# A transformer trunk with gated recurrence, forget-gate attention and gated feed-forward layers

A Trainium2 kernel in Tile, and a series of changes to it. Each change is traced through the code, then its result is given.

Activations stay in SBUF as columns of tokens, and most projections split their weights into a high and a low part and accumulate the products in PSUM banks of 512 fp32 columns. Many operands are streamed or stored with the two token halves interleaved, through helpers such as `by_tokens`, `to_tokens` and `turned`. Per-head work is written as generators (`hgrn`, `attend`), which `tick` advances between weight pieces so that it overlaps the projections. In `hgrn` each head builds a two-plane score tile `st` from a diagonal product, copies from PSUM and predicated copies per level. Data dependences order the engines; `held` and `tied` only add edges that shape the schedule.

## The inputs

The reference program's inputs, by name, type and shape:

~~~text
x: float32 [1, 256, 2048]
mix_norm: float32 [2, 2048]
ab_w_in: float32 [1, 2048, 6144]
ab_sp_w: float32 [1, 8, 128, 128]
ab_sp_b: float32 [1, 8, 128]
ab_v_norm: float32 [1, 1024]
hgrn_gamma: float32 [3, 1024]
hgrn_o_norm: float32 [1, 128]
ab_w_out: float32 [1, 2048, 2048]
c_w_in: float32 [1, 2048, 8208]
c_b_f: float32 [1, 16]
c_q_norm: float32 [1, 128]
c_k_norm: float32 [1, 128]
c_w_out: float32 [1, 2048, 2048]
ffn_norm: float32 [2, 2048]
ffn_w_up: float32 [2, 2048, 11264]
ffn_conv_w: float32 [2, 3, 11264]
ffn_conv_b: float32 [2, 11264]
ffn_w_down: float32 [2, 5632, 2048]
~~~

## The kernel

This version passes the check below. Parts that the changes do not touch are left out, as marked.

~~~python
import math
from contextlib import ExitStack
import concourse.bass as bass
import concourse.tile as tile
from concourse import mybir
from concourse._compat import with_exitstack
F32 = mybir.dt.float32
F32R = mybir.dt.float32r
U16 = mybir.dt.uint16
AF = mybir.ActivationFunctionType
ALU = mybir.AluOpType
AX = mybir.AxisListType
P = 128
S = 256
D = 2048
KT = D // P
NH = 8
CH = 16
HID = 5632
HT = HID // P
STEPS = ((3, 1), (3, 1), (3, 2), (2, 0))
BLK = 32
LAG = 6
FORGET = 4
PAIR = 5
WAIT = 4
PACE = 4
EPS = 1e-6
WARM = 8
SQUARES = (3, 3, 2, 2, 2, 2, 2)
FETCH = {0: (0, 1), 1: (1, 1), 2: (2, 2), 4: (4, 2), 6: (6, 2), 8: (8, 2), 10: (10, 2), 12: (12, 2), 14: (14, 2)}
LANE = 64
SMALL = 4
LEVELS = (64, 32, 16, 8, 4, 2, 1)
NL = len(LEVELS)
MCOLS = 2 * (NL + 1) * P
C_MIX, C_FFN, C_GAM = 0, 32, 64
C_ON, C_VN, C_QN, C_KN, C_BF = 88, 89, 97, 98, 99
C_CW = 100
C_CB = C_CW + 2 * 3 * 2 * HT
NPP = C_CB + 2 * 2 * HT
K_ID, K_TRI, K_CM, K_REV = 0, 128, 256, 384
NK = K_REV + P
LNEXP = "natural_log_exp_and_others"
TABLE = {AF.Ln: LNEXP, AF.Exp: LNEXP, AF.Sigmoid: "sigmoid_and_others",
         AF.Gelu: "gelu_and_others", AF.Silu: "silu_and_others"}
@with_exitstack
def tile_trunk(ctx: ExitStack, tc: tile.TileContext, x, pp_d, cst_d, mlev_d, msk_d,
               w_v, w_f, w_g, w_i, w_q, w_u, w_abo, w_cf, w_cqkv, w_cg, w_co, w_up, w_dn, spw_d, spb_d, out):
    nc = tc.nc
    V, SC, PE = nc.vector, nc.scalar, nc.tensor
    cp = ctx.enter_context(tc.tile_pool(name="cp", bufs=1))
    wp = ctx.enter_context(tc.tile_pool(name="wp", bufs=4))
    apool = ctx.enter_context(tc.tile_pool(name="ap", bufs=KT))
    tp = ctx.enter_context(tc.tile_pool(name="tp", bufs=2))
    pm = ctx.enter_context(tc.tile_pool(name="pm", bufs=4, space=bass.MemoryType.PSUM))
    count = [0]
    def nm(base):
        count[0] += 1
        return f"{base}_{count[0]}"
    xT = []
    xload = []
    for c0, n in ((0, 1), (1, 1), (2, 2), (4, 2), (6, 2), (8, 4), (12, 4)):
        t = cp.tile([P, n, S], F32, tag=f"x{c0}", name=f"x{c0}")
        xload.append((t, c0, n))
        xT += [t[:, i] for i in range(n)]
    part = {c0 + i: (t, i, c0 + n - 1) for t, c0, n in xload for i in range(n)}
    pp = cp.tile([P, -(-NPP // LANE) * LANE], F32, tag="pp", name="pp")
    cst = cp.tile([P, NK], F32, tag="cst", name="cst")
    ones = cp.tile([P, P], F32, tag="ones", name="ones")
    one1 = cp.tile([P, LANE], F32, tag="one1", name="one1")[:, 0:1]
    SC.dma_start(pp[:, 0:C_FFN], pp_d[:, 0:C_FFN])
    V.memset(ones, 1.0)
    V.memset(one1, 1.0)
    ident = cst[:, K_ID:K_ID + P]
    order = mybir.DependencyInfo(mybir.DependencyClass.NoSync, mybir.DependencyReason.DATA)
    epoch = {"set": None, "load": None, "ops": []}
    def act(out_, in_, func, **kw):
        name = TABLE.get(func)
        if name is not None and name != epoch["set"]:
            ld = SC.preload_act_table_set(name)
            for o in epoch["ops"]:
                tc.add_manual_dep(ld.ins, o.ins.name, order, reason="table order")
            epoch.update(set=name, load=ld, ops=[ld])
        r = SC.activation(out_, in_, func, **kw)
        if name is not None:
            tc.add_manual_dep(r.ins, epoch["load"].ins.name, order, reason="table order")
            epoch["ops"].append(r)
        return r
    def view(ap, off, *dims):
        return bass.AP(ap.tensor, ap.offset + off, [list(ap.ap[0])] + [list(d) for d in dims])
    def back(ap):
        return view(ap, P - 1, (-1, P))
    def turned(ap):
        return view(ap, 0, (1, 2), (2, P))
    def bank():
        return psum["pool"].tile([P, 512], F32, tag="px", name=nm("px"), bufs=psum["banks"])
    def banks(stack, n):
        psum.update(pool=stack.enter_context(tc.tile_pool(name=nm("px"), bufs=1, space=bass.MemoryType.PSUM)), banks=n)
        return psum["pool"]
# ... lines 101 to 103 left out
    def tick():
        steps[0] += 1
        while queue and len(flight) < depth[0]:
            flight.append(queue.pop(0))
        for g in list(flight):
            if next(g, flight) is flight:
                flight.remove(g)
    depth = [2]
    def start(g):
        if next(g, g) is not g:
            flight.append(g)
    warm = pm.tile([P, 512], F32, tag="pm", name="warm")
    for i in range(WARM):
        PE.matmul(warm[:, 0:P], ones, ones, start=True, stop=True)
    def drain():
        while flight or queue:
            tick()
    deep = {"pool": None, "turn": 0, "dma": None}
    def in_turn(r):
        if deep["dma"] is not None:
            tc.add_manual_dep(r.ins, deep["dma"].ins.name, order, reason="queue order")
        deep["dma"] = r
    def fetch_x(k):
        if k in FETCH:
            c0, n = FETCH[k]
            t, i, _ = part[c0]
            in_turn(nc.sync.dma_start(t[:, i:i + n], x[:, c0:c0 + n, :]))
    def three(n):
# ... lines 132 to 138 left out
        w = wpool.tile([P, n], F32, tag="w", name=nm("w"), bufs=nw)
        wh = pool.tile([P, n], F32R, tag="wh", name=nm("wh"), bufs=ns)
        wl = pool.tile([P, n], F32R, tag="wl", name=nm("wl"), bufs=ns)
        return w, wh, wl
    def apart(w, wh, wl, i=None):
        if i is None:
            w = w.rearrange("p (i b c) -> p i b c", i=2, b=2)
            wh, wl = (view(t, 0, (256, 2), (512, 2), (1, 256)) for t in (wh, wl))
        else:
            w = w[:, i * 512:(i + 1) * 512].rearrange("p (b c) -> p b c", b=2)
            wh, wl = (view(t, i * 256, (512, 2), (1, 256)) for t in (wh, wl))
        return halves(w, wh, wl)
    def halves(w, wh, wl):
        r = deep["wh"] = SC.activation(wh, w, AF.Copy)
        deep["wl"] = V.tensor_tensor(wl, w, wh.bitcast(F32), ALU.subtract)
        return r
    before = {}
    def in_order(what, r):
        if what in before:
            tc.add_manual_dep(r.ins, before[what].ins.name, order, reason="piece order")
        before[what] = r
    def weights(src, n, rows=None, parts=halves):
        w, wh, wl = three(n)
        in_order("w", nc.sync.dma_start(w if rows is None else w.rearrange("p (m c) -> p m c", m=rows), src))
        parts(w, wh, wl)
        for what in ("wh", "wl"):
            in_order(what, deep[what])
        return wh, wl
    def by_two(t, i):
        return view(t, i * 256, (1, 256), (512, 2))
    def to_two(ps):
        return view(ps, 0, (2, 256), (1, 2))
    def to_rows(ps):
        return view(ps, 0, (256, 2), (2, P), (1, 2))
    def cols2(ap):
        return ap.rearrange("p (b c) -> p b c", b=2)
    def cols4(ap):
        return ap.rearrange("p (a b c) -> p a b c", a=2, b=2)
    def of_two(ps):
        return view(ps, 0, (1, 2), (2, 256))
    def of_rows(ps):
        return view(ps, 0, (1, 2), (256, 2), (2, P))
    def by_rows(t, i):
        return view(t, i * P, (2 * P, 2), (1, P), (4 * P, 2))
    def project_first(wsrc, norm, then):
        ps = [[pm.tile([P, 512], F32, tag="pm", name=nm("pm")) for _ in range(2)] for _ in range(2)]
        def piece(k, c, g, wh, wl, ks, T):
            for i in ks:
                a = norm.a[k + i]
                for j, (o, t) in enumerate(((0, wh), (0, wl), (S, wh))):
                    deep["last"] = PE.matmul(to_two(ps[g][T]), a[:, o + T * P:o + (T + 1) * P], by_two(t, i),
                                             start=k + i + j == 0, stop=k + i == KT - 1 and j == 2)
# ... lines 191 to 241 left out
        deep["mm"] = deep["last"]
    def by_tokens(t, o):
        return view(t, o, (1, P), (P, 2))
    def to_tokens(ps):
        return view(ps, 0, (2, P), (1, 2))
    def of_tokens(ps, T):
        return view(ps, T, (2, P))
    def project(wsrc, acts, chunks=(8, 8), k0=0, run=2, parts=None):
        ps = pm.tile([P, 512], F32, tag="pm", name=nm("pm"))
        nk = sum(chunks)
        done = 0
        for c in chunks:
            lo = (k0 + done) * P
            if parts is None:
                tick()
            wh, wl = parts or weights(wsrc[:, lo:lo + c * P], c * P)
            for k1 in range(0, c, run):
                ks = range(k1, min(k1 + run, c))
                for t, os in ((wh, (0, S)), (wl, (0,))):
                    for k in ks:
                        for o in os:
                            deep["last"] = PE.matmul(to_tokens(ps), t[:, k * P:(k + 1) * P],
                                                     by_tokens(acts[done + k], o),
                                                     start=done + k + o == 0 and t is wh,
                                                     stop=t is wl and done + k == nk - 1)
            done += c
        return ps
    def project_tok(wsrc, norm, room=None):
        ps = [pm.tile([P, 512], F32, tag="pm", name=nm("pm")) for _ in range(2)]
# ... lines 271 to 289 left out
    def project_four(w4, acts, n, k0=0, ks=None, ps=None, more=False):
        begun = ps is not None
        ps = ps or [pm.tile([P, 512], F32, tag="pm", name=nm("pm")) for _ in range(2)]
        ks = ks or range(0, n, 2)
        for k in ks:
            tick()
            lo = (k0 + k) * P
            wh, wl = weights(w4[:, :, lo:lo + 2 * P].rearrange("m p c -> p m c"), 1024, 4)
            for T in range(2):
                for i in range(2):
                    a = acts(k + i) if callable(acts) else acts[k + i]
                    ah, al = a[:, T * P:(T + 1) * P], a[:, S + T * P:S + (T + 1) * P]
                    h, l = (by_rows(t, i) for t in (wh, wl))
                    PE.matmul(to_rows(ps[T]), ah, h, start=not begun and k + i == ks[0], stop=False)
                    PE.matmul(to_rows(ps[T]), ah, l, start=False, stop=False)
                    deep["mm"] = deep["last"] = PE.matmul(to_rows(ps[T]), al, h, start=False,
                                                          stop=not more and k + i == ks[-1] + 1)
        return ps
    def transposed(src, tmp, dst, queues=(nc.sync, nc.gpsimd)):
        blocks(src, tmp)
        moves(tmp, dst, queues)
    def blocks(src, tmp):
        for T in range(2):
            V.transpose(tmp.rearrange("p (b m i t) -> p b m i t", b=4, m=4, t=2)[:, :, :, :, T],
                        src(T).rearrange("p (m b j) -> p b m j", m=4, b=4))
    def moves(tmp, dst, queues=(nc.sync, nc.gpsimd), rows=range(4)):
        n = 2 * BLK
        for a in rows:
            for b in range(4):
                queues[(a + b) % len(queues)].dma_start(dst[BLK * b:BLK * (b + 1), :, a * n:(a + 1) * n],
                                  tmp[BLK * a:BLK * (a + 1), b * 4 * n:(b + 1) * 4 * n]
                                  .rearrange("p (m r) -> p m r", m=4))
    def split(dst, src, gain=None, eng=SC, turn=False):
        if turn:
            h, lo = (dst[:, i * S:(i + 1) * S].rearrange("p (t n) -> p t n", t=2) for i in range(2))
# ... lines 325 to 340 left out
    def held(r, last="wh"):
        tc.add_manual_dep(r.ins, deep[last].ins.name, order, reason="not before")
# ... lines 343 to 352 left out
    def rsq(dst, src, n):
        tag = "sq" if dst.shape[-1] == S else "rm"
        cols = dst.shape[-1] if dst.shape[-1] == S else LANE // math.prod(dst.shape[1:-1])
        m, t = (tp.tile(list(dst.shape[:-1]) + [max(cols, dst.shape[-1])], F32, tag=tag, name=nm(n_))
# ... lines 357 to 363 left out
    def sumsq(dst, src, sq):
        V.tensor_tensor(sq, src, src, ALU.mult)
        V.tensor_reduce(dst, sq.rearrange("p (h d) -> p h d", d=P), AX.X, ALU.add)
    class Norm:
        def __init__(self, col, turn=False):
            self.col = col
            self.turn = turn
            self.Rt = None
            self.a = [None] * KT
            self.acc = cp.tile([P, S], F32, tag="acc", name=nm("acc"), bufs=2)
            self.n = 0
        def feed_split(self, k, eng=SC):
            a = apool.tile([P, 512], F32R, tag="a", name=nm("a"), bufs=KT)
            split(a, xT[k], pp[:, self.col + k:self.col + k + 1], eng, self.turn)
            self.a[k] = a
        def feed_square(self, k, eng=None):
            if self.n == 0:
                r = SC.activation(self.acc, xT[k], AF.Square)
            else:
                sq = tp.tile([P, S], F32, tag="sq", name=nm("sq"))
                r = SC.activation(sq, xT[k], AF.Square)
            if "mm" not in deep:
                tc.add_manual_dep(r.ins, deep["hold"].ins.name, order, reason="not before")
# ... lines 387 to 389 left out
        def feed(self, k):
            self.feed_split(k)
            self.feed_square(k)
        def finish_tok(self):
            p2 = bank()
            for T in range(2):
                lhs = self.acc[:, T * P:(T + 1) * P] if not self.turn else view(self.acc, T, (2, P))
                r = PE.matmul(p2[:, 2 * T:2 * T + 2], lhs, ones[:, 0:2], start=True, stop=True)
                if "mm" in deep:
                    tc.add_manual_dep(r.ins, deep["mm"].ins.name, order, reason="not before")
            Rt = cp.tile([P, LANE], F32, tag="Rt", name=nm("Rt"), bufs=2)[:, 0:2]
# ... lines 401 to 426 left out
    def mixer_ab(norm):
        es = ExitStack()
        hp = es.enter_context(tc.tile_pool(name="hp", bufs=1))
        px = banks(es, 2)
        def quad(n):
            return hp.tile([P, 512], F32R, tag="two", name=nm(n), bufs=2 * NH)
        def keep(n):
            return hp.tile([P, S], F32, tag="mg" if n == "mg" else "lf", name=nm(n), bufs=NH)
        gv = []
        def finish():
            k = 0
            for n in SQUARES:
                for _ in range(n):
                    norm.feed_square(k)
                    k += 1
                yield
            yield
            yield from norm.finish_tok()
            bound()
        depth[0] = 4
        for g, ps in enumerate(project_first(w_v, norm, lambda: queue.append(finish()))):
            v = hp.tile([P, 2, 512], F32, tag="tok", name=nm("gv"), bufs=2)
# ... lines 449 to 452 left out
            else:
                last = ps
        A = norm.a
        def fetch_late(*args):
            r = SC.dma_start(*args)
            tc.add_manual_dep(r.ins, deep["hold"].ins.name, order, reason="queue order")
        fetch_late(cst, cst_d)
        fetch_late(pp[:, C_FFN:C_CW], pp_d[:, C_FFN:C_CW])
        def wide(n):
            return hp.tile([P, 1024], F32, tag="QK", name=nm(n), bufs=2)
        wt = [wide("wt").rearrange("p (h c) -> p h c", h=NH) for _ in range(2)]
        fetch_late(wt[0], spw_d)
        fetch_late(wt[1], spb_d.partition_broadcast(P))
        fetch_late(pp[:, C_CW:NPP], pp_d[:, C_CW:NPP])
        msk = hp.tile([P, NL * P], U16, tag="msk", name="msk")
        kst = hp.tile([P, NL - 1, 2, P], F32, tag="E", name="kst", bufs=2).rearrange("p a b c -> p (a b c)")[:, 0:NL * P]
        fetch_late(kst, msk_d)
        two = hp.tile([P, 2, P], F32, tag="pairs", name="pairs")
        def tables():
            yield
            near, tri = kst[:, (NL - 1) * P:NL * P], cst[:, K_TRI:K_TRI + P]
            held(V.tensor_copy(msk, kst), "wl")
            nc.gpsimd.tensor_tensor(two[:, 0], near, tri, ALU.mult)
            nc.gpsimd.tensor_tensor(two[:, 1], near, two[:, 0], ALU.subtract)
            nc.gpsimd.tensor_tensor(two, two, ident.unsqueeze(1).to_broadcast([P, 2, P]), ALU.add)
            yield
            held(V.tensor_tensor(wt[0], wt[0], cst[:, K_TRI:K_TRI + P].unsqueeze(1)
                                 .to_broadcast([P, NH, P]), ALU.mult), "wl")
        mg = [keep("mg") for _ in range(NH)]
        def tied(r):
            tc.add_manual_dep(r.ins, deep["last"].ins.name, order, reason="not before")
            return r
        def mix(h, ps):
            for c in range(2):
                d0 = (h % 4) * P
                tied(PE.matmul(ps[:, c * P:(c + 1) * P], gv[h // 4][:, c, d0:d0 + P], wt[0][:, h],
                               start=True, stop=True))
# ... lines 490 to 495 left out
        ss = hp.tile([P, LANE], F32, tag="ss", name="ss")
        def mixes():
# ... lines 498 to 505 left out
            for g in (1, 0):
                for T in range(2):
                    i = (2 * g + T) * 4
                    j = hp.tile([P, 512], F32, tag="junk", name=nm("junk"), bufs=1)
                    held(V.tensor_tensor(j, gv[g][:, T], gv[g][:, T], ALU.mult), "wl")
                    V.tensor_reduce(ss[:, i:i + 4], j.rearrange("p (h d) -> p h d", d=P), AX.X, ALU.add)
                    yield
            yield
# ... lines 514 to 523 left out
            for h in range(0, NH, 2):
                ps = bank()
                both = [mix(h + i, ps[:, i * S:(i + 1) * S]) for i in range(2)]
                for m in both:
                    next(m)
                for m in both:
                    next(m, None)
                yield
        Rr = hp.tile([P, LANE], F32, tag="Rr", name="Rr")[:, 0:2]
        ra, rb = (hp.tile([P, LANE], F32, tag=n, name=n)[:, 0:BLK] for n in ("ra", "rb"))
        def mirror():
            while norm.Rt is None:
                yield
            yield
            Rt = norm.Rt
            held(V.tensor_copy(ra, Rt[:, 1:2].to_broadcast([P, BLK])), "wl")
            V.tensor_copy(Rr[:, 0:1], Rt[:, 0:1])
            V.transpose(rb, ra)
            V.transpose(ra, view(rb, BLK - 1, (-1, BLK)))
            for a in range(4):
                V.tensor_copy(Rr[BLK * (3 - a):BLK * (4 - a), 1:2], ra[BLK * a:BLK * (a + 1), 0:1])
        gam = pp[:, C_GAM:C_GAM + 3 * NH]
        gm = hp.tile([P, LANE], F32, tag="gm", name="gm")
        mx, sm_, lb, omlb = (gm[:, i * NH:(i + 1) * NH] for i in range(4))
        ge = gm[:, 4 * NH:7 * NH]
        g3 = [gam[:, i * NH:(i + 1) * NH] for i in range(3)]
        e3 = [ge[:, i * NH:(i + 1) * NH] for i in range(3)]
        def bound():
            V.tensor_tensor(mx, g3[0], g3[1], ALU.max)
            V.tensor_tensor(mx, mx, g3[2], ALU.max)
            for i in range(3):
                V.tensor_tensor(e3[i], g3[i], mx, ALU.subtract)
            act(ge, ge, AF.Exp)
            V.tensor_tensor(omlb, e3[1], e3[2], ALU.add)
            V.tensor_tensor(sm_, omlb, e3[0], ALU.add)
            V.reciprocal(sm_, sm_)
            V.tensor_tensor(omlb, omlb, sm_, ALU.mult)
            V.tensor_tensor(lb, e3[0], sm_, ALU.mult)
            V.tensor_scalar(lb, lb, 2.0 ** -63, None, ALU.max)
# ... lines 563 to 566 left out
        def gates(j, z):
            for _ in range(LAG):
                yield
            for i in range(4):
                l = keep("lf")
                t = hp.tile([P, 4, P], F32, tag="two", name=nm("kq"), bufs=2 * NH)
                first, second = view(z, i * S, (2, P)), view(z, (i + 1) * S - 1, (-2, P))
                held(act(l[:, 0:P], first, AF.Sigmoid))
                held(act(l[:, P:S], second, AF.Sigmoid))
                held(act(t[:, 0], first, AF.Sigmoid, scale=-1.0))
                held(act(t[:, 3], second, AF.Sigmoid, scale=-1.0))
                h = len(kq)
                ks = view(t, 0, (3 * P, 2), (1, P))
                held(V.tensor_scalar(ks, ks, omlb[:, h:h + 1], None, ALU.mult), "wl")
                lf.append(l)
                kq.append(t)
                yield
        for j in range(2):
            ps = project_four(w_f[4 * j:4 * j + 4], A, KT)
            Rt = norm.Rt
            z, tmp = (hp.tile([P, 1024], F32, tag="E", name=nm(n), bufs=2) for n in ("zf", "tmp"))
            for T in range(2):
                SC.activation(cols4(z[:, T * 512:(T + 1) * 512]), of_rows(ps[T]), AF.Copy, scale=Rt[:, T:T + 1])
            t = hp.tile([P, 1024], F32, tag="o", name=nm("turn"), bufs=2)
            transposed(lambda T: z[:, T * 512:(T + 1) * 512], tmp, t.rearrange("p (m t) -> p m t", m=4))
# ... lines 592 to 595 left out
        sos = hp.tile([P, LANE], F32, tag="so", name="sos")[:, 0:2 * NH].rearrange("p (j t h) -> p j t h", j=2, t=2)
        H = P // 2
        sts = [hp.tile([P, 2, P], F32, tag=f"st{i}", name=f"st{i}") for i in range(4)]
        within = [px.tile([P, 512], F32, tag=f"lv{i}", name=f"lv{i}") for i in range(2)]
        for w in within:
            V.memset(w, 0.0)
        first = [0]
        def hgrn(h):
            l, t = lf[h], kq[h]
            d0 = (h % 4) * P
            while steps[0] < first[0]:
                yield
            first[0] = steps[0] + PACE
            yield
            held(SC.activation(l, l, AF.Identity, bias=lb[:, h:h + 1], scale=omlb[:, h:h + 1]))
            st = sts[h % 4]
            kd = hp.tile([P, 2, P], F32, tag="kd", name=nm("kd"), bufs=1)
            later, kb = view(l, 1, (P - 1, 2), (2, H)), view(kd, 1, (P - 1, 2), (2, H))
            held(V.reciprocal(kb, later), "wl")
            SC.activation(view(kd, 0, (P + 1, 2), (2, H)), view(t, 0, (3 * P + 1, 2), (2, H)), AF.Copy)
            nc.gpsimd.tensor_tensor(kb, kb, view(t, 1, (3 * P - 1, 2), (2, H)), ALU.mult)
            qs = view(t, 2 * P + 1, (-P - 1, 2), (2, H))
            nc.gpsimd.tensor_tensor(qs, qs, later, ALU.mult)
            tots = hp.tile([P, S], F32, tag="tot", name=nm("tot"), bufs=2)
            tot = {1: l}
            for n in reversed(LEVELS[1:]):
                m = P // n
                tot[2 * n] = tots[:, S - 2 * m:S - m]
                nc.gpsimd.tensor_tensor(tot[2 * n], view(tot[n], 0, (2, m)), view(tot[n], 1, (2, m)), ALU.mult)
            yield
            dg = bank()
            for T in range(2):
                for r in range(0, P, BLK):
                    tied(PE.matmul(dg[r:r + BLK, T * BLK:(T + 1) * BLK], kd[:, T, r:r + BLK], t[:, 2 - T, r:r + BLK],
                                   start=True, stop=True))
            held(V.tensor_tensor(st.rearrange("p a (b c) -> p a b c", c=BLK), view(dg, 0, (BLK, 2), (0, P // BLK), (1, BLK)),
                                 two.rearrange("p a (b c) -> p a b c", c=BLK), ALU.mult), "wl")
            yield
            qs = view(t, 2 * P, (1 - P, 2), (2, H))
            held(V.tensor_tensor(qs, qs, view(l, 0, (P + 1, 2), (2, H)), ALU.mult), "wl")
            E = hp.tile([P, NL - 1, 2, P], F32, tag="E", name=nm("E"), bufs=2)
            for li in reversed(range(NL)):
                n = LEVELS[li]
                m = P // n
                for sl in range(2 if n > 1 else 0):
                    to = P + n if sl else 3 * P + n
                    held(SC.activation(E[:, li, sl].rearrange("p (b two n) -> p b two n", two=2, n=n),
                                       view(t, P * sl, (2 * n, 64 // n), (to, 2), (1, n)), AF.Copy))
                if li:
                    both = view(t, 0, (2 * P + n, 2), (2 * n, P // n), (1, n))
                    held(V.tensor_tensor(both, both, view(tot[n], 1, (-1, 2), (2, m), (0, n)), ALU.mult), "wl")
                else:
                    even = view(t, 0, (P, 2), (1, n))
# ... lines 649 to 653 left out
            xps = bank()
            tied(PE.matmul(xps[:, 0:P], t[:, 0], t[:, 1], start=True, stop=True))
            places = [(xps, P)] + [(within[0], i * P) for i in range(4)] + [(within[1], 0)]
            for li in reversed(range(NL - 1)):
                for r in range(0, P, BLK):
                    o, n = (H - r // H * H, H) if li == 0 else (r ^ BLK if li == 1 else r, BLK)
                    d, c = places[li]
                    c += o if li else 0
                    deep["last"] = tied(PE.matmul(d[r:r + BLK, c:c + n], E[:, li, 0, r:r + BLK], E[:, li, 1, o:o + n],
                                                  start=True, stop=True))
            s128 = hp.tile([P, P], F32, tag="s128", name=nm("s128"), bufs=3)
            held(SC.activation(back(s128), xps[:, 0:P], AF.Copy))
            for r in (0, H):
                SC.activation(st[r:r + H, r // H, H - r:P - r], xps[r:r + H, P:P + H], AF.Copy)
            for li in reversed(range(1, NL - 1)):
                n = LEVELS[li]
                d, c = places[li]
                sv = view(st[:, 1], 0, (2 * n, 64 // n), (n - P, 2), (1, n))
                held(V.copy_predicated(sv, *(t_.rearrange("p (b two n) -> p b two n", two=2, n=n)
                                             for t_ in (msk[:, li * P:(li + 1) * P], d[:, c:c + P]))), "wl")
            s1 = hp.tile([P, P], F32, tag="s1", name=nm("s1"), bufs=2)
            SC.activation(back(s1), st[:, 1], AF.Copy)
            for _ in range(5 + (h < NH - 1)):
                yield
# ... lines 678 to 680 left out
            op = bank()
            i0, i1 = (itok[:, T, d0:d0 + P] for T in range(2))
            tied(PE.matmul(op[:, 0:P], st[:, 0], i0, start=True, stop=True))
            tied(PE.matmul(op[:, P:S], s128, i0, start=True, stop=False))
            tied(PE.matmul(op[:, P:S], s1, i1, start=False, stop=True))
            o = os_[h // 4]
            held(SC.activation(o[:, :, d0:d0 + P], op[:, 0:S].rearrange("p (t d) -> p t d", t=2), AF.Copy))
            so = sos[:, h // 4]
            ot = op[:, S:S + P]
            for T in range(2):
                SC.activation(ot, o[:, T, d0:d0 + P], AF.Square, scale=Rt[:, T:T + 1],
                              accum_out=so[:, T, h % 4:h % 4 + 1])
            if h % 4 == 3:
# ... lines 694 to 701 left out
        def values(j):
            ps = project_tok(w_i[j], norm, lambda: hp.tile([P, 512], F32R, tag="ar", name=nm("ar"), bufs=3))
            itok = hp.tile([P, 2, 512], F32, tag="tok", name=nm("itok"), bufs=2)
            for T in range(2):
                SC.activation(cols2(itok[:, T]), of_two(ps[T]), AF.Copy, scale=Rr[:, T:T + 1])
            itoks.append((itok, steps[0]))
        silu = []
        def gated(j):
# ... lines 710 to 720 left out
            tmp = hp.tile([P, 1024], F32, tag="tok", name=nm("tmp"), bufs=2)
# ... lines 722 to 733 left out
        for h in range(NH):
            if h in (4, 7):
                values(len(itoks))
            while len(kq) <= h:
                tick()
            if h % 4 == 0:
                os_.append(hp.tile([P, 2, 512], F32, tag="o", name=nm("o"), bufs=2))
            ps = project(w_q[h], A)
            SC.activation(kq[h][:, 2], of_tokens(ps, 0), AF.Copy)
            SC.activation(back(kq[h][:, 1]), of_tokens(ps, 1), AF.Copy)
            queue.append(hgrn(h))
        for j in range(2):
            ps = project_four(w_g[4 * j:4 * j + 4], A, KT)
            gz.append(wide("gz").rearrange("p (t c) -> p t c", t=2))
            for T in range(2):
                SC.activation(cols4(gz[j][:, T]), of_rows(ps[T]), AF.Copy, scale=Rt[:, T:T + 1])
            queue.append(gated(j))
        def spatial(j, z):
# ... lines 752 to 761 left out
        for j in range(2):
            ps = project_four(w_u[4 * j:4 * j + 4], A, KT)
            z, tmp = (hp.tile([P, 1024], F32, tag="E", name=nm(n), bufs=2) for n in ("zu", "tmp"))
            for T in range(2):
                SC.activation(cols4(z[:, T * 512:(T + 1) * 512]), of_rows(ps[T]), AF.Copy, scale=Rt[:, T:T + 1])
            t = hp.tile([P, 1024], F32, tag="tok", name=nm("turn"), bufs=2)
            transposed(lambda T: z[:, T * 512:(T + 1) * 512], tmp, t.rearrange("p (m t) -> p m t", m=4))
# ... lines 769 to 771 left out
        def product(k):
            n = (k + 8) % KT
            while yB[n] is None:
                tick()
            return yB[n]
        def stretch(q, ks, **kw):
            return project_four(w_abo[4 * q:4 * q + 4], product, KT, ks=ks, **kw)
        ahead = None
        for q in range(4):
# ... lines 781 to 788 left out
            z = hp.tile([P, 2, 512], F32, tag="tok", name=nm("zo"), bufs=2)
            tmp = hp.tile([P, 1024], F32, tag="E", name=nm("tmp"), bufs=2)
# ... lines 791 to 797 left out
    def mixer_c(norm):
        es = ExitStack()
        hp = es.enter_context(tc.tile_pool(name="cpool", bufs=1))
        dp = es.enter_context(tc.tile_pool(name="dp", bufs=1, space=bass.MemoryType.DRAM))
        deep.update(pool=es.enter_context(tc.tile_pool(name="cw", bufs=1)), turn=0, more=1)
        A = norm.a
        w2 = hp.tile([P, KT, CH], F32, tag="w2", name="w2")
        def fetch():
            for _ in range(FORGET):
                yield
            w = hp.tile([P, D], F32, tag="big", name="w_cf", bufs=1)
            nc.sync.dma_start(w, w_cf)
            for _ in range(LAG):
                yield
            held(V.tensor_tensor(w2, w.rearrange("p (k c) -> p k c", k=KT)[..., 0:CH],
                                 pp[:, norm.col:norm.col + KT].unsqueeze(2).to_broadcast([P, KT, CH]), ALU.mult), "wl")
# ... lines 814 to 820 left out
        gq = hp.tile([P, LANE], F32, tag="gq", name="gq")[:, 0:1]
        V.tensor_scalar(gq, pp[:, C_QN:C_QN + 1], pp[:, C_KN:C_KN + 1], float(P) ** -0.5, ALU.mult, ALU.mult)
        ct = hp.tile([P, 2, 2 * CH], F32, tag="ct", name="ct")[..., 0:CH]
        cb = hp.tile([P, D], F32, tag="big", name="cb", bufs=1).rearrange("p (h s) -> p h s", s=S)
        def forget():
            ps = pm.tile([P, 512], F32, tag="pm", name=nm("pm"))
# ... lines 827 to 834 left out
        def sums(ps, pr):
            yield
            yield
            Rq = hp.tile([P, LANE], F32, tag="Rq", name="Rq")
            full = [hp.tile([P, 6, P], F32, tag="pt", name=nm("rows"), bufs=2).rearrange("p m q -> p (m q)")
# ... lines 840 to 844 left out
            R = rows[1][:, 2 * S:3 * S]
# ... lines 846 to 867 left out
            cd.insert(0, dp.tile([CH, S], F32, tag="cd", name="cd"))
            nc.gpsimd.dma_start(cd[0], fc[0:CH, :])
            spread(0)
        def spread(g):
            c = 4 * (g % 2)
            nc.gpsimd.dma_start(cb[:, c:c + 4], cd[0][4 * g:4 * g + 4].partition_broadcast(P))
        def columns(fc):
            ps = bank()
            for T in range(2):
                PE.transpose(ps[:, T * P:(T + 1) * P], fc[:, T * P:(T + 1) * P], ident)
            V.tensor_copy(ct, ps[:, 0:S].rearrange("p (t c) -> p t c", t=2)[..., 0:CH])
# ... lines 879 to 881 left out
        def attend(hs, q, k, v, o, rs, mark):
# ... lines 883 to 886 left out
            for h in hs:
                tq, tk = q[:, h % 4], k[:, h % 4]
                k0 = hp.tile([P, P], F32, tag="k0", name=nm("k0"), bufs=2)
                kk = hp.tile([P, 2, S], F32R, tag="kk", name=nm("kk"), bufs=2)
                qq = hp.tile([P, 2, P], F32R, tag="qq", name=nm("qq"), bufs=2)
                q1 = view(tq, 1, (2, P))
                kh, kl = (kk[:, j].rearrange("p (t n) -> p t n", t=2) for j in range(2))
                held(SC.activation(k0, view(tk, 0, (2, P)), AF.Copy, scale=gq))
                held(SC.activation(kh, turned(tk), AF.Copy, scale=gq))
                held(SC.activation(qq[:, 0], q1, AF.Copy))
                held(V.scalar_tensor_tensor(kl, turned(tk), gq, kh.bitcast(F32), ALU.mult, ALU.subtract), "wl")
                held(V.tensor_tensor(qq[:, 1], q1, qq[:, 0].bitcast(F32), ALU.subtract), "wl")
                qks.append((view(tq, 0, (2, P)), k0, qq, kk))
            yield
            sc = hp.tile([P, 6, P], F32, tag="sc", name=nm("sc"), bufs=1)
            scf = sc.rearrange("p a b -> p (a b)")
            sps = [bank() for _ in qks]
            for sp, (q0, k0, qq, kk) in zip(sps, qks):
                PE.matmul(sp[:, 0:P], q0, k0, start=True, stop=True)
            for sp, (q0, k0, qq, kk) in zip(sps, qks):
                for a, b in ((0, 0), (0, 1), (1, 0)):
                    PE.matmul(sp[:, P:3 * P], qq[:, a], by_tokens(kk[:, b], 0), start=a + b == 0, stop=a == 1)
            sums = []
            for i, (h, sp) in enumerate(zip(hs, sps)):
                c0 = 3 * P * i
                parts = ((c0, c0 + P), (c0 + P, c0 + 3 * P))
                V.scalar_tensor_tensor(scf[:, c0:c0 + P], sp[:, 0:P], ct[:, 0, h:h + 1], cb[:, h % 8, 0:P],
                                       ALU.add, ALU.subtract)
                V.scalar_tensor_tensor(sc[:, 3 * i + 1:3 * i + 3], view(sp, P, (1, 2), (2, P)), ct[:, 1, h:h + 1],
                                       cb[:, h % 8].rearrange("p (t n) -> p t n", t=2), ALU.add, ALU.subtract)
                V.tensor_tensor(sc[:, 3 * i:3 * i + 3:2], sc[:, 3 * i:3 * i + 3:2],
                                cst[:, K_CM:K_CM + P].unsqueeze(1).to_broadcast([P, 2, P]), ALU.add)
                mxs = hp.tile([P, LANE], F32, tag="mxs", name=nm("mxs"), bufs=2)[:, 0:2]
                sms = rs[:, :, h % 4:h % 4 + 1]
                for T, (a, b) in enumerate(parts):
                    V.tensor_reduce(mxs[:, T:T + 1], scf[:, a:b], AX.X, ALU.max, negate=True)
                for T, (a, b) in enumerate(parts):
                    act(scf[:, a:b], scf[:, a:b], AF.Exp, bias=mxs[:, T:T + 1], accum_out=sms[:, T])
                sums.append(sms)
            summed[0] += len(hs)
            yield
            yield
            tmp = hp.tile([P, 6 * P], F32, tag="ptmp", name=nm("ptmp"), bufs=2)
            for i, sms in enumerate(sums):
                t = V.transpose(tmp.rearrange("p (b m i) -> p b m i", b=4, m=6)[:, :, 3 * i:3 * i + 3],
                                sc[:, 3 * i:3 * i + 3].rearrange("p m (b j) -> p b m j", b=4))
                if i == 0:
                    held(t, "wl")
            yield
            n = 6 * BLK
            pt = hp.tile([P, 6, P], F32, tag="pt", name=nm("pt"), bufs=2)
            for a in range(4):
                for b in range(4):
                    nc.gpsimd.dma_start(pt[BLK * b:BLK * (b + 1), :, BLK * a:BLK * (a + 1)],
                                        tmp[BLK * a:BLK * (a + 1), b * n:(b + 1) * n]
                                        .rearrange("p (m r) -> p m r", m=6))
                if a == 1:
# ... lines 944 to 946 left out
            pair = [hp.tile([P, 2, S], F32R, tag=n, name=nm(n), bufs=1) for n in ("ph", "pl")]
            near = pt.rearrange("p (i m) q -> p i (m q)", i=2)[:, :, 0:S]
            held(SC.activation(pair[0], near, AF.Copy))
            held(V.tensor_tensor(pair[1], near, pair[0].bitcast(F32), ALU.subtract), "wl")
            yield
            vs, v1 = v
            ops = [bank() for _ in hs]
            for a, b in ((0, 0), (2, 2), (0, 1), (1, 0)):
                for i, h in enumerate(hs):
                    d0 = (h % 4) * P
                    if a == 2:
                        PE.matmul(of_tokens(ops[i], 1), v1[:, d0:d0 + P], pt[:, 3 * i + 2], start=False, stop=False,
                                  skip_group_check=True)
                    else:
                        PE.matmul(ops[i][:, 0:S], vs[a][:, d0:d0 + P], by_tokens(pair[b][:, i], 0),
                                  start=a + b == 0, stop=a == 1,
                                  skip_group_check=True)
            for op, h in zip(ops, hs):
                SC.activation(o[:, h % 4], op[:, 0:S], AF.Copy)
                left[0] -= 1
        def piece(tag, bufs):
            return hp.tile([P, 1024], F32, tag=tag, name=nm(tag), bufs=bufs).rearrange("p (t c) -> p t c", t=2)
        def flat(t):
            return t.rearrange("p t c -> p (t c)")
        def heads(t):
            return flat(t).rearrange("p (m t) -> p m t", m=4)
        def turn_rows(ps, ss, j, dst, mark):
            z, tmp = piece("z", 2), flat(piece("tmp", 2))
            for T in range(2):
                SC.activation(cols2(z[:, T]), of_two(ps[T]), AF.Copy, scale=Rt[:, T:T + 1])
            yield
            for T in range(2):
# ... lines 979 to 987 left out
        for g in range(CH // 4):
            qkv, mark = [], []
            ss = hp.tile([P, 2, 2, LANE // 4], F32, tag="ss", name=nm("ss"), bufs=2)[..., 0:4]
            for j in range(3):
# ... lines 992 to 997 left out
                if j == 2:
                    vs = [hp.tile([P, 512], F32R, tag=n, name=nm(n), bufs=2) for n in ("vh", "vl")]
                    v1 = hp.tile([P, 512], F32, tag="v", name=nm("v"), bufs=2)
# ... lines 1001 to 1012 left out
            rss.append(hp.tile([P, LANE], F32, tag="rs", name=nm("rs"), bufs=CH // 4)[:, 0:8]
# ... lines 1014 to 1017 left out
        def gate(q, z):
# ... lines 1019 to 1034 left out
            def product(i):
                held(V.tensor_tensor(heads(t)[:, i], heads(t)[:, i], os_[q][:, i], ALU.mult), "wl")
            product(0)
            yield
            for i in range(4):
                if i < 3:
                    product(i + 1)
                if not room:
                    tag, n, of = places.pop(0)
                    w = hp.tile([P, n * 512], F32R, tag=tag, name=nm("yc"), bufs=of)
# ... lines 1045 to 1057 left out
        def product(k):
            while yB[k] is None:
                tick()
            return yB[k]
        nxt = Norm(C_FFN + KT, turn=True)
        def stretch(q, ks, **kw):
            return project_four(w_co[4 * q:4 * q + 4], product, KT, ks=ks, **kw)
# ... lines 1065 to 1078 left out
    def ffn(l, norm, last):
        es = ExitStack()
        hp = es.enter_context(tc.tile_pool(name="fp", bufs=1))
        deep.update(pool=es.enter_context(tc.tile_pool(name="fw", bufs=1)), turn=0, more=2)
        A = norm.a
        depth[0] = 4
        nxt = None if last else Norm(C_MIX + KT)
        def room():
            return (hp.tile([P, 1024], F32, tag="tmp", name=nm("tmp"), bufs=1),
                    hp.tile([P, 4, S], F32, tag="zt", name=nm("zt"), bufs=2))
        def four(j0):
            ps = project_four(w_up[l, j0:j0 + 4], A, KT)
            tmp, zt = room()
            def empty():
                while norm.Rt is None:
                    yield
                z = [hp.tile([P, 512], F32, tag="z", name=nm("z"), bufs=2) for _ in range(2)]
                for T in range(2):
                    SC.activation(cols4(z[T]), of_rows(ps[T]), AF.Copy, scale=norm.Rt[:, T:T + 1])
                transposed(lambda T: z[T], tmp, zt)
                for _ in range(LAG):
                    yield
            return zt, empty()
        def conv(z, j, half):
            def w(i):
                c = C_CW + (l * 3 + i) * 2 * HT + j
                return pp[:, c:c + 1]
            cb = C_CB + l * 2 * HT + j
            c = hp.tile([P, S], F32, tag="conv", name=nm("conv"), bufs=6)
# ... lines 1108 to 1111 left out
        def up(j0):
            za, ea = four(j0)
            ca = []
            def gate():
                yield from ea
                for i in range(4):
                    a = conv(za[:, i], j0 + i, 0)
                    act(a, a, AF.Silu)
                    ca.append(a)
                    yield
            start(gate())
            zb, eb = four(HT + j0)
            def fill():
                yield from eb
                for i in range(4):
                    b = conv(zb[:, i], HT + j0 + i, 1)
                    V.tensor_tensor(b, b, ca[i], ALU.mult)
                    t = hp.tile([P, 512], F32R, tag="hid", name=nm("hid"), bufs=20)
                    split(t, b, turn=True)
                    hid.append(t)
                    yield
            start(fill())
        y = hp.tile([P, 2, D], F32, tag="y", name=nm("y"))
# ... lines 1135 to 1154 left out
        def finish_x(m):
            if last:
                t, i, end = part[m]
                if m >= KT - 4:
                    nc.sync.dma_start(out[:, m, :], xT[m])
                elif m == end:
                    nc.sync.dma_start(out[:, m - i:m + 1, :], t)
            else:
                nxt.feed(m)
# ... lines 1164 to 1227 left out
def kernel(**inputs):
# ... lines 1229 to 1232 left out
    a = {k: np.asarray(v) for k, v in inputs.items()}
    def cols(v):
        return np.ascontiguousarray(v.reshape(-1, P).T)
    def blocks(w, n=P):
        k, m = w.shape
        return np.ascontiguousarray(
            w.reshape(k // P, P, m // n, n).transpose(2, 1, 0, 3)).reshape(m // n, P, k // P * n)
# ... lines 1240 to 1247 left out
    def ab(part):
        c = "uvqfig".index(part) * (D // 2)
        return a["ab_w_in"][0][:, c:c + D // 2]
# ... lines 1251 to 1268 left out
    for name, v in arrays.items():
        v = np.ascontiguousarray(v)
        feed[f"in_{name}"] = v
        args.append(nc.dram_tensor(f"in_{name}", v.shape, F32, kind="ExternalInput").ap())
    args.append(nc.dram_tensor("out", (P, KT, S), F32, kind="ExternalOutput").ap())
# ... lines 1274 to 1278 left out
~~~

## The check

Each version is built for the chip and then run in the instruction-level simulator with its race detector on. The run must end, and the outputs must be finite and agree with the reference within bounds. A version can fail by a data race (a PSUM bank conflict among them), a semaphore race, a deadlock, NaN or inf, wrong values, a read of memory that it has not written, or a refusal by the build. The simulator fills memory that was never written with NaN and refuses most reads of bytes that still belong to an earlier tile. Tile gives a tile its slot at its first write; tiles of one tag take their slots in the order in which the code first writes them, while other ready work may be reordered; a deadlock over slots is found when the kernel is built.

## Change 1, to the kernel above

~~~diff
--- before.py
+++ after.py
@@ -905,15 +905,15 @@
                 PE.matmul(sp[:, 0:P], q0, k0, start=True, stop=True)
             for sp, (q0, k0, qq, kk) in zip(sps, qks):
                 for a, b in ((0, 0), (0, 1), (1, 0)):
-                    PE.matmul(sp[:, P:3 * P], qq[:, a], by_tokens(kk[:, b], 0), start=a + b == 0, stop=a == 1)
+                    PE.matmul(sp[:, P:3 * P], qq[:, a], kk[:, b], start=a + b == 0, stop=a == 1)
             sums = []
             for i, (h, sp) in enumerate(zip(hs, sps)):
                 c0 = 3 * P * i
                 parts = ((c0, c0 + P), (c0 + P, c0 + 3 * P))
                 V.scalar_tensor_tensor(scf[:, c0:c0 + P], sp[:, 0:P], ct[:, 0, h:h + 1], cb[:, h % 8, 0:P],
                                        ALU.add, ALU.subtract)
-                V.scalar_tensor_tensor(sc[:, 3 * i + 1:3 * i + 3], view(sp, P, (1, 2), (2, P)), ct[:, 1, h:h + 1],
-                                       cb[:, h % 8].rearrange("p (t n) -> p t n", t=2), ALU.add, ALU.subtract)
+                V.scalar_tensor_tensor(scf[:, c0 + P:c0 + 3 * P], sp[:, P:3 * P], ct[:, 1, h:h + 1], cb[:, h % 8],
+                                       ALU.add, ALU.subtract)
                 V.tensor_tensor(sc[:, 3 * i:3 * i + 3:2], sc[:, 3 * i:3 * i + 3:2],
                                 cst[:, K_CM:K_CM + P].unsqueeze(1).to_broadcast([P, 2, P]), ALU.add)
                 mxs = hp.tile([P, LANE], F32, tag="mxs", name=nm("mxs"), bufs=2)[:, 0:2]
~~~

The change feeds `kk[:, b]` to the score matmuls in stored order instead of through `by_tokens`, and adds the bias from `sp[:, P:3 * P]` into `scf` in one contiguous pass. Two things are to be checked: whether column order agrees between `sp`, `cb[:, h % 8]` and `scf`, and whether `scf[:, c0 + P:c0 + 3 * P]` covers the same elements as `sc[:, 3 * i + 1:3 * i + 3]`.

`kh` and `kl` are written from `turned(tk)`, whose element (t, n) is column t + 2n of the interleaved `tk`, so column t*128 + n of `kk[:, b]` is key t*128 + n. Passed as `kk[:, b]`, the matmuls for (0, 0), (0, 1) and (1, 0) all write key j to `sp` column 128 + j; the first sets `start`, the last `stop`. The new add reads `sp[:, P:3 * P]` in that order. `cb[:, h % 8]` is taken column by column, and its former reading, `"p (t n) -> p t n"`, walked the same 256 columns in the same order. Key j meets bias j.

`scf` is `sc.rearrange("p a b -> p (a b)")` of a [128, 6, 128] tile, so plane a starts at column 128a. With `c0 = 3 * P * i`, columns c0 + 128 to c0 + 383 are planes 3i + 1 and 3i + 2, each whole: the 256 elements of `sc[:, 3 * i + 1:3 * i + 3]`. Element (t, n) lands at t*128 + n in both forms, so the mask, maximum and exponential find each score in its place.

Verdict: it passes the check.

Result: the version passed the check.

## Change 2, to the kernel above

~~~diff
--- before.py
+++ after.py
@@ -684,7 +684,7 @@
             tied(PE.matmul(op[:, P:S], s128, i0, start=True, stop=False))
             tied(PE.matmul(op[:, P:S], s1, i1, start=False, stop=True))
             o = os_[h // 4]
-            held(SC.activation(o[:, :, d0:d0 + P], op[:, 0:S].rearrange("p (t d) -> p t d", t=2), AF.Copy))
+            SC.activation(o[:, :, d0:d0 + P], op[:, 0:S].rearrange("p (t d) -> p t d", t=2), AF.Copy)
             so = sos[:, h // 4]
             ot = op[:, S:S + P]
             for T in range(2):
@@ -739,8 +739,10 @@
             if h % 4 == 0:
                 os_.append(hp.tile([P, 2, 512], F32, tag="o", name=nm("o"), bufs=2))
             ps = project(w_q[h], A)
-            SC.activation(kq[h][:, 2], of_tokens(ps, 0), AF.Copy)
-            SC.activation(back(kq[h][:, 1]), of_tokens(ps, 1), AF.Copy)
+            z = tp.tile([P, S], F32, tag="ev", name=nm("ev"), bufs=3)
+            SC.activation(z, ps[:, S:2 * S], AF.Copy)
+            V.tensor_tensor(kq[h][:, 2], ps[:, 0:P], z[:, 0:P], ALU.add)
+            V.tensor_tensor(back(kq[h][:, 1]), ps[:, P:S], z[:, P:S], ALU.add)
             queue.append(hgrn(h))
         for j in range(2):
             ps = project_four(w_g[4 * j:4 * j + 4], A, KT)
@@ -905,7 +907,7 @@
                 PE.matmul(sp[:, 0:P], q0, k0, start=True, stop=True)
             for sp, (q0, k0, qq, kk) in zip(sps, qks):
                 for a, b in ((0, 0), (0, 1), (1, 0)):
-                    PE.matmul(sp[:, P:3 * P], qq[:, a], by_tokens(kk[:, b], 0), start=a + b == 0, stop=a == 1)
+                    PE.matmul(sp[:, P:3 * P], qq[:, a], kk[:, b], start=a + b == 0, stop=a == 1)
             sums = []
             for i, (h, sp) in enumerate(zip(hs, sps)):
                 c0 = 3 * P * i
~~~

The change drops `held` from one copy into `o`, evacuates each `w_q` projection by adding two halves of `ps` through a tile `z`, and feeds `kk[:, b]` to the score matmuls without `by_tokens`. Two things are to be checked: whether `project` fills both halves of `ps` in the order these adds read, and whether `view(sp, P, (1, 2), (2, P))` matches the column order the score matmuls write.

`project` has one output pattern, `to_tokens(ps)`, which is `view(ps, 0, (2, P), (1, 2))`: columns 2n + t, so 0 to 255. The offsets 0 and `S` in `os` select the high and the low part of `acts`, and both accumulate into those same columns. `project` never writes columns 256 to 511, yet `SC.activation(z, ps[:, S:2 * S], AF.Copy)` reads exactly those. Tag `pm` has four slots, and the `project_four` passes over `w_f` alone have filled four earlier tiles over all 512 columns, so that half of the bank still belongs to an earlier `pm` tile. The read is refused; a chip would add stale sums. `ps[:, 0:P]` is also in the wrong order, since T is the parity of the column.

`view(sp, P, (1, 2), (2, P))` expects key t*128 + n at column 128 + 2n + t, while `kk[:, b]` puts it at 128 + t*128 + n. This second fault only misplaces scores, which shows when finished outputs are compared; the refused read ends the run before that.

Verdict: it reads memory that it has not written, or goes out of bounds.

Result: the version read memory that it had not written, or went out of bounds.

~~~text
RuntimeError: Attempt to read data for psum tensor pm_171_966 (id: 13) accessed memory that's potentially conflicting with
  - pm_98_535 (line 292, id: 6)
~~~

## Change 3, to the kernel above

~~~diff
--- before.py
+++ after.py
@@ -607,11 +607,11 @@
                 yield
             first[0] = steps[0] + PACE
             yield
-            held(SC.activation(l, l, AF.Identity, bias=lb[:, h:h + 1], scale=omlb[:, h:h + 1]))
+            SC.activation(l, l, AF.Identity, bias=lb[:, h:h + 1], scale=omlb[:, h:h + 1])
             st = sts[h % 4]
             kd = hp.tile([P, 2, P], F32, tag="kd", name=nm("kd"), bufs=1)
             later, kb = view(l, 1, (P - 1, 2), (2, H)), view(kd, 1, (P - 1, 2), (2, H))
-            held(V.reciprocal(kb, later), "wl")
+            V.reciprocal(kb, later)
             SC.activation(view(kd, 0, (P + 1, 2), (2, H)), view(t, 0, (3 * P + 1, 2), (2, H)), AF.Copy)
             nc.gpsimd.tensor_tensor(kb, kb, view(t, 1, (3 * P - 1, 2), (2, H)), ALU.mult)
             qs = view(t, 2 * P + 1, (-P - 1, 2), (2, H))
@@ -628,11 +628,12 @@
                 for r in range(0, P, BLK):
                     tied(PE.matmul(dg[r:r + BLK, T * BLK:(T + 1) * BLK], kd[:, T, r:r + BLK], t[:, 2 - T, r:r + BLK],
                                    start=True, stop=True))
-            held(V.tensor_tensor(st.rearrange("p a (b c) -> p a b c", c=BLK), view(dg, 0, (BLK, 2), (0, P // BLK), (1, BLK)),
-                                 two.rearrange("p a (b c) -> p a b c", c=BLK), ALU.mult), "wl")
+            for r in range(0, P, BLK):
+                V.tensor_tensor(st[r:r + BLK, :, r:r + BLK], dg[r:r + BLK, 0:2 * BLK].rearrange("p (a b) -> p a b", a=2),
+                                two[r:r + BLK, :, r:r + BLK], ALU.mult)
             yield
             qs = view(t, 2 * P, (1 - P, 2), (2, H))
-            held(V.tensor_tensor(qs, qs, view(l, 0, (P + 1, 2), (2, H)), ALU.mult), "wl")
+            V.tensor_tensor(qs, qs, view(l, 0, (P + 1, 2), (2, H)), ALU.mult)
             E = hp.tile([P, NL - 1, 2, P], F32, tag="E", name=nm("E"), bufs=2)
             for li in reversed(range(NL)):
                 n = LEVELS[li]
~~~

The change removes `held` from four instructions in `hgrn` and replaces the full masked write of `st` by four writes of its diagonal blocks. Two things are to be checked: whether the instructions without `held` still fit a schedule that ends, and whether every element of `st` read afterwards has been written with the value that head needs.

`held` adds one `order` edge from the wrapped instruction to the last `wh` or `wl` piece. The four instructions keep their data dependences: the instructions on `later` and `qs` still read `l` after the `AF.Identity` activation, and `kd` is still first written head by head. Taking edges away cannot close a circle, so the schedule ends.

The new writes cover `st[r:r + BLK, :, r:r + BLK]` for r = 0, 32, 64, 96. The copies from `xps` add `st[0:64, 0, 64:128]` and `st[64:128, 1, 0:64]`. In plane 1 the predicated copies address only even blocks of `n` = 32, 16, 8, 4 and 2; column 126 lies in blocks 3, 7, 15, 31 and 63, all odd, and so does column 127. In partitions 0 to 95 these two columns of `st[:, 1]` have no writer, and where `msk` is zero a predicated copy leaves more elements untouched.

`SC.activation(back(s1), st[:, 1], AF.Copy)` takes all 128 columns. For head 0, `sts[0]` is partly unwritten; a chip would carry stale bytes into the output.

Verdict: it reads memory that it has not written, or goes out of bounds.

Result: the version read memory that it had not written, or went out of bounds.

~~~text
RuntimeError: Attempt to read data for sbuf tensor st0_957 (id: 185) accessed memory that's partially uninitialized
~~~

## Change 4, on top of change 1

~~~diff
--- before.py
+++ after.py
@@ -596,6 +596,8 @@
         sos = hp.tile([P, LANE], F32, tag="so", name="sos")[:, 0:2 * NH].rearrange("p (j t h) -> p j t h", j=2, t=2)
         H = P // 2
         sts = [hp.tile([P, 2, P], F32, tag=f"st{i}", name=f"st{i}") for i in range(4)]
+        for st in sts:
+            V.memset(st, 0.0)
         within = [px.tile([P, 512], F32, tag=f"lv{i}", name=f"lv{i}") for i in range(2)]
         for w in within:
             V.memset(w, 0.0)
@@ -628,8 +630,9 @@
                 for r in range(0, P, BLK):
                     tied(PE.matmul(dg[r:r + BLK, T * BLK:(T + 1) * BLK], kd[:, T, r:r + BLK], t[:, 2 - T, r:r + BLK],
                                    start=True, stop=True))
-            held(V.tensor_tensor(st.rearrange("p a (b c) -> p a b c", c=BLK), view(dg, 0, (BLK, 2), (0, P // BLK), (1, BLK)),
-                                 two.rearrange("p a (b c) -> p a b c", c=BLK), ALU.mult), "wl")
+            for r in range(0, P, BLK):
+                held(V.tensor_tensor(st[r:r + BLK, :, r:r + BLK], dg[r:r + BLK, 0:2 * BLK]
+                                     .rearrange("p (a b) -> p a b", a=2), two[r:r + BLK, :, r:r + BLK], ALU.mult), "wl")
             yield
             qs = view(t, 2 * P, (1 - P, 2), (2, H))
             held(V.tensor_tensor(qs, qs, view(l, 0, (P + 1, 2), (2, H)), ALU.mult), "wl")
@@ -955,14 +958,13 @@
                 for i, h in enumerate(hs):
                     d0 = (h % 4) * P
                     if a == 2:
-                        PE.matmul(of_tokens(ops[i], 1), v1[:, d0:d0 + P], pt[:, 3 * i + 2], start=False, stop=False,
+                        PE.matmul(ops[i][:, P:S], v1[:, d0:d0 + P], pt[:, 3 * i + 2], start=False, stop=False,
                                   skip_group_check=True)
                     else:
-                        PE.matmul(ops[i][:, 0:S], vs[a][:, d0:d0 + P], by_tokens(pair[b][:, i], 0),
-                                  start=a + b == 0, stop=a == 1,
+                        PE.matmul(ops[i][:, 0:S], vs[a][:, d0:d0 + P], pair[b][:, i], start=a + b == 0, stop=a == 1,
                                   skip_group_check=True)
             for op, h in zip(ops, hs):
-                SC.activation(o[:, h % 4], op[:, 0:S], AF.Copy)
+                SC.activation(turned(o[:, h % 4]), op[:, 0:S].rearrange("p (t n) -> p t n", t=2), AF.Copy)
                 left[0] -= 1
         def piece(tag, bufs):
             return hp.tile([P, 1024], F32, tag=tag, name=nm(tag), bufs=bufs).rearrange("p (t c) -> p t c", t=2)
~~~

The change clears `sts` once, writes only the diagonal blocks of `st` per head, and keeps the attention output matmuls in stored column order, with `turned` applied when `o` is written. Two things are to be checked: whether the parts of `st` outside those blocks are right for each head sharing a tile, and whether the columns of `ops` and `turned(o[:, h % 4])` name the same tokens.

`sts` has four tiles for eight heads, so heads h and h + 4 share one. Every head writes the four diagonal blocks of both planes. Outside them write only the copies from `xps`, into `st[0:64, 0, 64:128]` and `st[64:128, 1, 0:64]`, and `copy_predicated` under `msk`, a table filled once in `tables`. Regions and mask are equal for all heads, so an element there is either rewritten by each head or still 0.0 from the clear. Zero is its due value: partition block r of `dg` holds only products with the same 32 positions, so nothing valid could come from it for other blocks.

`near` joins planes 3i and 3i + 1 of `pt`, so column m*128 + q of `pair[b][:, i]` is query m*128 + q, and in stored order it goes to that column of `ops[i]`. Plane 3i + 2, the second query half, accumulates into `ops[i][:, P:S]`, the same tokens. `turned(o[:, h % 4])` puts (t, n) at column 2n + t, where the interleaved columns of `op` went in the version it starts from.

Verdict: it passes the check.

Result: the version passed the check.

## Change 5, on top of change 4

~~~diff
--- before.py
+++ after.py
@@ -630,9 +630,8 @@
                 for r in range(0, P, BLK):
                     tied(PE.matmul(dg[r:r + BLK, T * BLK:(T + 1) * BLK], kd[:, T, r:r + BLK], t[:, 2 - T, r:r + BLK],
                                    start=True, stop=True))
-            for r in range(0, P, BLK):
-                held(V.tensor_tensor(st[r:r + BLK, :, r:r + BLK], dg[r:r + BLK, 0:2 * BLK]
-                                     .rearrange("p (a b) -> p a b", a=2), two[r:r + BLK, :, r:r + BLK], ALU.mult), "wl")
+            held(V.tensor_tensor(st.rearrange("p a (b c) -> p a b c", c=BLK), view(dg, 0, (BLK, 2), (0, P // BLK), (1, BLK)),
+                                 two.rearrange("p a (b c) -> p a b c", c=BLK), ALU.mult), "wl")
             yield
             qs = view(t, 2 * P, (1 - P, 2), (2, H))
             held(V.tensor_tensor(qs, qs, view(l, 0, (P + 1, 2), (2, H)), ALU.mult), "wl")
~~~

The change replaces the four diagonal-block products into `st` by one product over the whole tile, reading `dg` with a zero step and masking with `two`, while the clear of `sts` stays. Two things are to be checked: whether every element of `dg` that the repeated view reads has been written, and whether `two` is zero wherever `st` must be zero after this product.

Eight matmuls write `dg[r:r + BLK, T * BLK:(T + 1) * BLK]`, for r = 0, 32, 64, 96 and T = 0, 1: columns 0 to 63 in all 128 partitions. `view(dg, 0, (BLK, 2), (0, P // BLK), (1, BLK))` reads column 32a + c, at most 63, and the zero step only repeats it for the four column blocks. Every element read has been written.

The product writes 2 × 4 × 32 columns, all of `st`, so neither the clear nor an earlier head on the same tile leaves anything behind; outside the diagonal blocks `two` alone decides. `two[:, 0]` is `near` times `tri` plus `ident`, and `two[:, 1]` is the rest of `near` plus `ident`. `near` is the slice of level `NL - 1`, where `n` is 1: it pairs a position with its neighbour in a block of two. Two divides 32, so these pairs and the diagonal lie inside the 32 × 32 blocks and `two` is zero elsewhere. The lines that build `msk_d` are left out, but the kernel above forms `st` from this very product with no clear in front, and it passes.

Verdict: it passes the check.

Result: the version passed the check.

## Change 6, to the kernel above

~~~diff
--- before.py
+++ after.py
@@ -905,7 +905,7 @@
                 PE.matmul(sp[:, 0:P], q0, k0, start=True, stop=True)
             for sp, (q0, k0, qq, kk) in zip(sps, qks):
                 for a, b in ((0, 0), (0, 1), (1, 0)):
-                    PE.matmul(sp[:, P:3 * P], qq[:, a], by_tokens(kk[:, b], 0), start=a + b == 0, stop=a == 1)
+                    PE.matmul(sp[:, P:3 * P], qq[:, a], kk[:, b], start=a + b == 0, stop=a == 1)
             sums = []
             for i, (h, sp) in enumerate(zip(hs, sps)):
                 c0 = 3 * P * i
~~~

The change passes `kk[:, b]` to the score matmuls in stored order instead of through `by_tokens`, and leaves the instructions that read `sp` as they were. Two things are to be checked: whether the column order written to `sp[:, P:3 * P]` is the one `view(sp, P, (1, 2), (2, P))` assumes, and whether the three accumulating matmuls pair the same key with each column.

`kh` and `kl` are filled from `turned(tk)`, which puts key t*128 + n at column t*128 + n of `kk[:, b]`. Streamed in stored order, key j goes to `sp` column 128 + j. The unchanged add reads `view(sp, P, (1, 2), (2, P))`: for position (t, n) it takes column 128 + t + 2n, which now holds key 2n + t. That position stands for key t*128 + n, both in `cb[:, h % 8]` and in `sc`. The two numbers agree only for keys 0 and 255; key 1 gets the score of key 2, key 128 that of key 1. In plane 3i + 1, which receives no mask from `K_CM`, positions n from 64 carry scores of the even keys 128 to 254.

The three matmuls use `kk[:, 0]`, `kk[:, 1]` and `kk[:, 0]` in the same order, so their sums belong to one key per column. That place holds, but the sum is read for another key.

All 256 columns are written and finite, so nothing is refused. The softmax weights of queries 128 to 255 then multiply the wrong rows of `vs` and `v1`, and these output rows are wrong.

Verdict: it gives wrong values.

Result: the version gave wrong values.

~~~text
output 0 (1, 256, 2048): relative error 9.366e-02 (under 2e-2 is asked for); farthest at (0, 202, 528): 11.11941909790039 for 5.777233600616455
~~~

## Change 7, on top of change 4

~~~diff
--- before.py
+++ after.py
@@ -908,7 +908,7 @@
                 PE.matmul(sp[:, 0:P], q0, k0, start=True, stop=True)
             for sp, (q0, k0, qq, kk) in zip(sps, qks):
                 for a, b in ((0, 0), (0, 1), (1, 0)):
-                    PE.matmul(sp[:, P:3 * P], qq[:, a], kk[:, b], start=a + b == 0, stop=a == 1)
+                    PE.matmul(sp[:, P:3 * P], qq[:, a], by_tokens(kk[:, b], 0), start=a + b == 0, stop=a == 1)
             sums = []
             for i, (h, sp) in enumerate(zip(hs, sps)):
                 c0 = 3 * P * i
~~~

The change restores `by_tokens` on `kk[:, b]` in the score matmuls and leaves the other attention instructions as they were. Two things are to be checked: whether the three matmuls accumulating into `sp[:, P:3 * P]` pair the same key with each column, and whether the column order they write is the one in which the add into `scf` takes `sp` and `cb[:, h % 8]`.

`by_tokens(kk[:, b], 0)` is a view with steps (1, P) and (P, 2): n runs outside, t inside. `kk[:, b]` holds key t*128 + n at column t*128 + n, because `kh` and `kl` were filled through `turned(tk)`. All three matmuls use this view, so each adds key t*128 + n into `sp` column 128 + 2n + t. The pairing within a column holds.

The add in the version it starts from reads `sp[:, P:3 * P]` straight into `scf[:, c0 + P:c0 + 3 * P]`, beside `cb[:, h % 8]` straight. Position j therefore receives the score of key (j % 2)*128 + j // 2, with the bias of key j. Position 1 gets key 128, position 2 gets key 1; only positions 0 and 255 agree. Plane 3i + 1 is given no `K_CM` mask, and its odd positions now carry scores of keys 128 to 191.

After the transposes the weight at position j multiplies value row j of `vs` or `v1`. Every operand is written and finite, so the run ends, with queries 128 to 255 attending to the wrong keys.

Verdict: it gives wrong values.

Result: the version gave wrong values.

~~~text
output 0 (1, 256, 2048): relative error 9.355e-02 (under 2e-2 is asked for); farthest at (0, 136, 1383): -9.015999794006348 for -3.514413356781006
~~~
